# A change to a kernel

A Trainium2 kernel in raw Bass. Each change is traced through the code before it is run; then its result is given, and at the end why.

## The inputs

From the reference program:

~~~python
D_MODEL = 1024
BATCH = 1
SEQ = 512
DEPTH = 2
RW_HEADS = 8
RW_HEAD_DIM = 64
RW_WIDTH = RW_HEADS * RW_HEAD_DIM
RW_DECAY_RANK = 64
RW_ICLR_RANK = 64
RW_GATE_RANK = 128
RW_COLS = 3 * RW_WIDTH + RW_DECAY_RANK + RW_ICLR_RANK + RW_GATE_RANK
RW_GN_EPS = 64e-5
RET_HEADS = 4
RET_QK_DIM = 64
RET_V_DIM = 128
RET_QK_WIDTH = RET_HEADS * RET_QK_DIM
RET_V_WIDTH = RET_HEADS * RET_V_DIM
RET_COLS = 2 * RET_QK_WIDTH + 2 * RET_V_WIDTH
RET_CHUNK = 128
ROPE_BASE = 10000.0
SG_GROUPS = 4
SG_CHUNK = 128
SG_WIDTH = 512
SG_GROUP_DIM = SG_WIDTH // SG_GROUPS
SG_COLS = 2 * SG_WIDTH
N_BRANCH = 3
BRANCH_WIDTH = 512
GATE_COLS = N_BRANCH * D_MODEL
IN_COLS = RW_COLS + RET_COLS + SG_COLS + GATE_COLS
D_FF = 2816
CONV_WIDTH = 3
EPS = 1e-6
DEPTH_2 = 1
MEM_LEN = 256
HEAD_DIM = 64
CONV_CH = D_MODEL // 4
ATTN_HEADS = (3 * D_MODEL // 4) // HEAD_DIM
ATTN_WIDTH = ATTN_HEADS * HEAD_DIM
MIX_WIDTH = CONV_CH + ATTN_WIDTH
IN_WIDTH = 2 * CONV_CH + 3 * ATTN_WIDTH
MEM_HEADS = 4
def setup_inputs(seed=0):
    out = dict(first_inputs(seed))
    for name, value in second_inputs(seed + 1).items():
        if name != "x":
            out[name + "_2"] = value
    return out
def setup_inputs(seed=0):
    import zlib
    import numpy as np
    out = dict(_drawn_inputs(seed))
    spreads = {}
    factors = {'rw_w_up': 8.0,
     'rw_a0': 2.961,
     'rw_k_k': 3.79,
     'rw_k_a': 2.928,
     'rw_lnx_g': 2.936,
     'sg_ln_g': 3.261,
     'sg_ln_b': 5.347,
     'conv_ln_g_2': 3.464,
     'conv_ln_b_2': 4.935,
     'conv_out_g_2': 4.209,
     'xattn_norm_g_2': 8.0,
     'mem_norm_g_2': 8.0,
     'b_group_2': 26.408,
     'b_router_2': 58.08,
     'final_norm_g_2': 7.918,
     'moe_norm_g_2': 8.0}
    for name, (base, spread) in spreads.items():
        noise = np.random.default_rng([zlib.crc32(name.encode()), seed]).standard_normal(out[name].shape)
        drawn = base * np.exp(spread * noise) if base else spread * noise
        out[name] = __import__('jax').numpy.asarray(drawn.astype(out[name].dtype))
    for name, factor in factors.items():
        out[name] = (out[name] * factor).astype(out[name].dtype)
    return out
~~~

## The kernel

This version passes the check below. Parts that the changes do not touch are left out, as marked.

~~~python
from contextlib import ExitStack
import numpy as np
import concourse.bass as bass
from concourse import mybir
F32 = mybir.dt.float32
F32R = mybir.dt.float32r
ALU = mybir.AluOpType
ACT = mybir.ActivationFunctionType
AX = mybir.AxisListType
P = 128
D = 1024
S = 512
# ... lines 13 to 15 left out
RW_T = 14
PAIRS = RW_W // P
C = 64
# ... lines 19 to 23 left out
DECAY = float(np.exp(-0.5))
RET_HEADS = 4
SG_GROUPS = 4
# ... lines 27 to 40 left out
LCOLS = {}
_n = 0
for _name, _k in (("mu", 14), ("w0", 4), ("a0", 4), ("k_k", 4), ("k_a", 4), ("r_k", 4),
                  ("lnx_g", 4), ("lnx_b", 4), ("norm2_g", 8)):
    LCOLS[_name] = (_n, _n + _k)
# ... lines 46 to 70 left out
def next_cols(T, sync, which):
    sync.dma_start(T.lc[:, :], pick(T.dram["layer_cols"], which)).then_inc(T.sems["next"]["cols"], 16)
# ... lines 73 to 83 left out
def rsqrt(act, sem, before, out, sums, scale, eps):
    act.activation(out, sums, ACT.Ln, bias=eps, scale=scale).then_inc(sem, 1)
    act.wait_ge(sem, before + 1)
    act.activation(out, out, ACT.Exp, scale=-0.5).then_inc(sem, 1)
FRONT_CHUNKS = 17
FRONT_SEMS = ("w_full*2 w_hi w_lo done half took*2 clock mean_ready "
              "ret_loaded masks_loaded rotated swapped*4 scored decayed summed squared sq_summed rooted ret_done "
# ... lines 91 to 97 stand in the diff
        def at(home, skip, name, *shape, dt=F32):
            return over(nc, home + skip * 1024, "front_" + name, *shape, dt=dt)
        y_sg, y_rw, p, alpha, runs, beta, bonus, spare = homes
        self.early_hi = at(p, 0, "early_hi", KD, S, dt=F32R)
        early_lo = at(p, 16, "early_lo_a", 4, S, dt=F32R), at(y_sg, 0, "early_lo_b", 4, S, dt=F32R)
        scaled = at(runs, 0, "scaled_a", 4, S), at(beta, 0, "scaled_b", 4, S)
        self.early_lo = lambda k: early_lo[k // 4][:, k % 4, :]
        self.scaled = lambda k: scaled[k // 4][:, k % 4, :]
        self.r = at(spare, 16, "r", S)
        self.qk, self.g = at(alpha, 0, "qk", 4, S), at(runs, 0, "g", 4, S)
        self.vt, self.decay = at(spare, 0, "vt", 4, S), at(y_rw, 0, "decay", RET_HEADS, S)
        self.cossin, self.ret_tmp = at(spare, 8, "cossin", 2, S), at(spare, 12, "ret_tmp", 2, S)
        self.sc, self.rstd = at(spare, 16, "sc", 4, S), at(spare, 24, "rstd", S)
        self.swapped = at(spare, 18, "swapped", 4, S)
# ... lines 112 to 117 stand in the diff
        self.sq, self.rk = at(spare, 18, "sq", 2, S), over(nc, T.w_home + (12 + KD) * 256 * 4, "front_rk", 2, S)
FRONT_ORDER = (0, 1, 2, 3, 4, 5, 6, 9, 10, 11, 12, 13, 14, 15, 16, 7, 8)
TOKEN_CHUNKS = (2, 3, 7, 8)
RW_FIRST, U_FIRST = 18, 30
def token_chunk(c):
    return c in TOKEN_CHUNKS
def front_tile(n):
    return n if n < RW_FIRST else (4, 0, 5, 1, 6, 2, 7, 3, 8, 9, 10, 11)[n - RW_FIRST]
def front_phase(nc, T, f, stale, weights, layer, R, homes, y_ret, y_sg):
    p, nxt = R.p, T.sems["next"]
    jobs, half = 2 * FRONT_CHUNKS, KD // 2
    col = lambda name, j: T.lc[:, LCOLS[name][0] + j:LCOLS[name][0] + j + 1]
    B = FrontWork(nc, T, homes)
    qk, vt, g, u, v = B.qk, B.vt, B.g, y_sg, B.v
    def h_parts(n):
        if Z_JOBS <= n < EARLY_JOBS:
            return (lambda k: B.early_hi[:, k, :]), B.early_lo
        return (lambda k: T.h_hi[:, k, :]), (lambda k: T.h_lo[:, k, :])
    with ExitStack() as ctx:
        def part(name, *shape, dt=F32):
            return ctx.enter_context(nc.sbuf_tensor(f"front_{name}", [P, *shape], dt))
# ... lines 139 to 144 stand in the diff
            if token_chunk(c):
                return T.w[:, s, t * half * 256:(t + 1) * half * 256].rearrange("p (k c) -> p k c", k=half)
            return T.w[:, s, 0:KD * 256].rearrange("p (k c) -> p k c", k=KD)[:, :, t * P:t * P + P]
        def split(w, c, t):
# ... lines 149 to 154 left out
        def _(sync):
# ... lines 156 to 158 left out
            sync.dma_start(R.masks[:, :, :], T.dram["rmask"]).then_inc(f["masks_loaded"], 16)
# ... lines 160 to 165 left out
            for c in range(2, FRONT_CHUNKS):
                sync.wait_ge(f["w_lo"], 2 * (c - 2) + 2)
                sync.dma_start(T.w[:, c % 2, 0:KD * 256], weights(FRONT_ORDER[c])).then_inc(f["w_full"][c % 2], 16)
                if c in (2, 3):
                    for t in range(2):
                        sync.wait_ge(f["took"][t], c - 1)
                        swap_halves(sync, B.swapped[:, 2 * (c - 2) + t, :], qk[:, 2 * (c - 2) + t, :],
                                    f["swapped"][2 * (c - 2) + t])
                if c == 10:
                    sync.wait_ge(f["ret_done"], RET_HEADS)
                    sync.dma_start(B.up[:, :], R.up()[:, 0, :]).then_inc(f["prep_loaded"], 16)
# ... lines 177 to 181 left out
        def _(pool):
# ... lines 183 to 192 left out
            def grow(j):
                pool.wait_ge(f["run_ready"], 2 * j + 2)
                pool.wait_ge(f["rk_ready"], j + 1)
                nc.gpsimd.tensor_tensor(p[:, 4 + j, :], p[:, 4 + j, :], B.w[:, j, :], ALU.mult)
                nc.gpsimd.tensor_tensor(by_chunk(p[:, j, :]), by_chunk(p[:, j, :]), R.runs[:, j, :, 1:C + 1],
                                        ALU.mult).then_inc(f["grown"], 1)
            nc.gpsimd.memset(mean128[:, :], 1.0 / P).then_inc(f["mean_ready"], 1)
            for n in range(jobs):
                low(n)
                if n in (21, 22, 23, 24):
# ... lines 203 to 208 stand in the diff
                c, t = n // 2, n % 2
                pe.wait_ge(f["w_hi"], n + 1)
                hi, lo = split(w_hi, c, t), split(w_lo, c, t)
                h_hi, h_lo = h_parts(n)
                if n == Z_JOBS:
                    pe.wait_ge(f["early_hi"], KD)
                    pe.wait_ge(f["early_lo"], KD)
                for m in range(4):
                    bank = T.ps[m // 2][:, (m % 2) * 256:(m % 2) * 256 + 256]
                    if t == 0 and m % 2 == 0:
                        pe.wait_ge(f["took"][m // 2], c)
# ... lines 220 to 229 left out
            def feature_job(n):
                c, t = n // 2, n % 2
                pe.wait_ge(f["took"][t], c)
                pe.wait_ge(f["w_hi"], n + 1)
                h_hi, h_lo = h_parts(n)
                if n == EARLY_JOBS:
                    pe.wait_ge(f["copied_hi"], KD)
                    pe.wait_ge(f["copied_lo"], KD)
# ... lines 238 to 253 left out
            def values(h):
                if h == 0:
                    for t in range(2):
                        pe.wait_ge(f["took"][t], 4)
# ... lines 258 to 270 left out
            def mix(group):
                if group == 0:
                    pe.wait_ge(f["w_masked"], 1)
                    pe.wait_ge(f["normed"], 4)
                for m in range(4):
                    mm = nc.tensor.matmul(T.ps[2 + group][:, m * P:m * P + P], v[:, m, group * P:group * P + P],
                                          B.wsT[:, group * P:group * P + P], start=True, stop=True)
                mm.then_inc(f["mixed"], 1)
            def decay_and_rate(j):
# ... lines 280 to 284 left out
                else:
                    pe.wait_ge(f["decay_ready"], j)
                    pe.wait_ge(f["rate_ready"], j)
# ... lines 288 to 291 left out
            def sum_kk(j):
                if j:
                    pe.wait_ge(f["guarded"], j)
                else:
                    pe.wait_ge(f["decay_ready"], PAIRS)
                    pe.wait_ge(f["rate_ready"], PAIRS)
                pe.wait_ge(f["kk_squared"], j + 1)
                nc.tensor.matmul(T.ps[6][:, :], T.head_ones[:, :], B.sq[:, j % 2, :], start=True, stop=True).then_inc(
                    f["kk_summed"], 1)
            def sum_rk(j):
                if j:
                    pe.wait_ge(f["rk_taken"], j)
                pe.wait_ge(f["rk_ready"], j + 1)
# ... lines 305 to 327 left out
        def _(act):
            def high(n):
# ... lines 330 to 334 left out
                nc.scalar.copy(split(w_hi, c, t), raw(c, t)).then_inc(f["w_hi"], 1)
            def high_h(ks):
                for k in ks:
                    act.wait_ge(f["h_scaled"], k + 1)
                    nc.scalar.copy(B.early_hi[:, k, :], B.scaled(k)).then_inc(f["early_hi"], 1)
            def keep_high_h(ks):
                act.wait_ge(f["done"], Z_JOBS)
                for k in ks:
                    act.wait_ge(f["early_hi"], k + 1)
                    nc.scalar.copy(T.h_hi[:, k, :], B.early_hi[:, k, :].bitcast(F32)).then_inc(f["copied_hi"], 1)
            def take_tokens(n, b):
# ... lines 346 to 353 left out
                return nc.scalar.copy(out, bank)
            def take(n):
                c, bank = n // 2, T.ps[n % 2][:, :]
                if c < 2:
                    return nc.scalar.copy(qk[:, n, :], bank)
                if c < 6:
# ... lines 360 to 366 stand in the diff
            def root(h):
                act.wait_ge(f["sq_summed"], h + 1)
                if h:
                    act.wait_ge(f["ret_done"], h)
                rsqrt(act, f["rooted"], 2 * h, B.rstd[:, :], T.ps[7][:, :], 1.0, T.eps(EPS))
            def low_rank():
                act.wait_ge(f["shifted"], 2)
# ... lines 374 to 376 left out
            def decay_and_rate(j):
                act.wait_ge(f["decay_summed"], j + 1)
                nc.scalar.activation(B.w[:, j, :], T.ps[6][:, :], ACT.Sigmoid, bias=col("w0", j)).then_inc(
                    f["decay_ready"], 1)
                act.wait_ge(f["rate_summed"], j + 1)
                nc.scalar.activation(B.a[:, j, :], T.ps[7][:, :], ACT.Sigmoid, bias=col("a0", j)).then_inc(
                    f["rate_ready"], 1)
            def grow(j):
                act.wait_ge(f["scanned"], j + 1)
                nc.scalar.activation(R.runs[:, j, :, 1:C + 1], by_chunk(B.w[:, j, :]), ACT.Exp,
                                     scale=-DECAY).then_inc(f["run_ready"], 1)
                nc.scalar.activation(B.w[:, j, :], B.w[:, j, :], ACT.Exp, scale=DECAY).then_inc(f["run_ready"], 1)
# ... lines 389 to 392 left out
            def root_kk(j):
                act.wait_ge(f["guarded"], j + 1)
                norm = B.norm[:, j % 2, :]
                nc.scalar.activation(norm, norm, ACT.Ln, scale=2.0 ** 17).then_inc(f["kk_rooted"], 1)
                act.wait_ge(f["kk_rooted"], 2 * j + 1)
                nc.scalar.activation(norm, norm, ACT.Exp, scale=-0.5, bias=T.half_17ln2[:, :]).then_inc(
                    f["kk_rooted"], 1)
            def take_rk(j):
                if j == 0:
                    act.wait_ge(f["mixed"], SG_GROUPS)
                act.wait_ge(f["rk_summed"], j + 1)
                nc.scalar.copy(R.bonus[:, j, :], T.ps[7][:, :]).then_inc(f["rk_taken"], 1)
            high(0)
            high(1)
            rsqrt(act, f["r_rooted"], 0, B.r[:, :], T.ps[6][:, :], 1.0 / D, T.eps(EPS))
            for n in range(jobs):
                c, t = n // 2, n % 2
                if n == 8:
                    act.wait_ge(f["early_lo"], KD)
                if token_chunk(c) and t == 1:
                    act.wait_ge(f["half"], TOKEN_CHUNKS.index(c) + 1)
                    take_tokens(n, 0).then_inc(f["took"][0], 1)
# ... lines 415 to 417 left out
                if token_chunk(c):
                    if t == 1:
                        take_tokens(n, 1).then_inc(f["took"][1], 1)
                else:
                    take(n).then_inc(f["took"][t], 1)
# ... lines 423 to 432 left out
                if n == 18:
                    root_tokens()
                if n in (19, 20, 21, 22):
                    decay_and_rate(n - 19)
# ... lines 437 to 442 stand in the diff
                    take_rk((n - 25) // 2)
        @block.vector
        def _(dve):
            link = Chain(dve, f["clock"])
            def rotate(t):
# ... lines 448 to 451 left out
                dve.sem_inc(f["rotated"], 1)
# ... lines 453 to 460 left out
            def head_out(h):
                dve.wait_ge(f["rooted"], 2 * h + 2)
                link(nc.vector.tensor_tensor(B.ret_tmp[:, 0, :], T.ps[6][:, :], B.rstd[:, :], ALU.mult))
                dve.wait_ge(f["took"][h % 2], 5 + h // 2)
                nc.vector.tensor_tensor(y_ret[:, h, :], B.ret_tmp[:, 0, :], g[:, h, :], ALU.mult).then_inc(
                    f["ret_done"], 1)
            def shift(t, n, d):
                dve.wait_ge(f["took"][n % 2], n // 2 + 1)
                nc.vector.tensor_tensor(d[:, 1:S], p[:, t, 0:S - 1], p[:, t, 1:S], ALU.subtract)
                link(nc.vector.tensor_scalar(d[:, 0:1], p[:, t, 0:1], -1.0, None, ALU.mult))
                nc.vector.scalar_tensor_tensor(out=p[:, t, :], in0=d, scalar=col("mu", t), in1=p[:, t, :],
# ... lines 472 to 477 stand in the diff
                link(nc.vector.bn_stats(stats[:, m, :], v[:, m, :]))
                nc.vector.bn_aggr(mv[:, m, :], stats[:, m, :]).then_inc(f["stats"], 1)
            def centre(m):
                dve.wait_ge(f["sg_rooted"], 2)
                nc.vector.tensor_scalar(v[:, m, :], v[:, m, :], mv[:, m, 0:1], sg_rstd[:, m:m + 1], ALU.subtract,
                                        ALU.mult).then_inc(f["centred"], 1)
            def mix_tmp(group):
# ... lines 485 to 493 stand in the diff
                nc.vector.tensor_tensor(y_sg[:, group, :], mix_tmp(group), u[:, group, :], ALU.mult)
            def scan(j):
                dve.wait_ge(f["decay_ready"], j + 1)
# ... lines 497 to 514 stand in the diff
                                               op0=ALU.mult, op1=ALU.mult).then_inc(f["rk_ready"], 1)
            def guard(j):
                dve.wait_ge(f["kk_summed"], j + 1)
# ... lines 518 to 532 stand in the diff
                dve.wait_ge(f["r_rooted"], 2)
                for k in range(KD):
                    nc.vector.scalar_tensor_tensor(out=B.scaled(k), in0=T.xT[:, k, :], scalar=T.ng[:, k:k + 1],
                                                   in1=B.r[:, :], op0=ALU.mult, op1=ALU.mult).then_inc(
                                                       f["h_scaled"], 1)
            def scale_tables():
                dve.wait_ge(f["ret_loaded"], 32)
                for e in range(2):
                    nc.vector.tensor_tensor(B.cossin[:, e, :], B.cossin[:, e, :], B.r[:, :], ALU.mult).then_inc(
                        f["tables_scaled"], 1)
                dve.wait_ge(f["tables_scaled"], 2)
            def low_h():
                for k in range(KD):
                    dve.wait_ge(f["early_hi"], k + 1)
                    nc.vector.tensor_tensor(B.early_lo(k), B.scaled(k), B.early_hi[:, k, :].bitcast(F32),
                                            ALU.subtract).then_inc(f["early_lo"], 1)
            def keep_low_h():
                dve.wait_ge(f["done"], Z_JOBS)
                dve.wait_ge(f["early_lo"], KD)
                for k in range(KD):
                    nc.vector.tensor_copy(T.h_lo[:, k, :], B.early_lo(k).bitcast(F32)).then_inc(f["copied_lo"], 1)
            shifts = []
            scale_h()
# ... lines 556 to 563 stand in the diff
            for t in range(4):
                rotate(t)
            for h in range(RET_HEADS):
                decays(h)
                if h == 3:
                    shift(12, 12, B.sg_tmp[:, 0, :])
                    shift(13, 13, B.sg_tmp[:, 1, :])
                head_out(h)
            dve.wait_ge(f["ret_done"], RET_HEADS)
            link(nc.vector.memset(R.runs[:, :, :, 0:1], 1.0))
# ... lines 574 to 577 left out
                centre(m)
            scan(0)
            keys(0)
            scan(1)
# ... lines 582 to 606 stand in the diff
    def sb(kb, name, *shape):
        return over(nc, home + kb * 1024, "rec_" + name, *shape)
    def own_buffers(X, units):
        X.LT, X.X, X.XT, X.T1, X.BT0, X.BT1 = (units(n) for n in "LT X XT T1 BT0 BT1".split())
# ... lines 611 to 613 left out
    spare = iter(range(12))
    weights = T.w.rearrange("p s c -> p (s c)")
    def in_weights(_):
        i = next(spare)
# ... lines 618 to 621 left out
    rmask = R.masks
# ... lines 623 to 629 left out
    for c in range(NCH // 4):
        with nc.Block() as block:
# ... lines 632 to 639 left out
            def _(act):
                for s, B in enumerate(sets):
                    for n, t in enumerate((B.bT, B.kT, B.vT)):
                        act.wait_ge(pre[s]["turned"], n + 1)
                        nc.scalar.copy(flat(t[:, :, :]), T.ps[4 * s + n][:, :]).then_inc(
                            pre[s]["turned_taken"], 1)
                for lev in range(LEVELS):
                    for s, B in enumerate(sets):
                        act.wait_ge(pre[s]["t1_done"], lev + 1)
                        nc.scalar.copy(flat(B.T1[:, :, :]), T.ps[4 * s + 3][:, :]).then_inc(
# ... lines 650 to 695 left out
            def _(pe):
                for s, B in enumerate(sets):
# ... lines 698 to 700 left out
                    beta, kappa, alpha, rho = (of_tokens(t) for t in (R.beta, R.kappa, R.alpha, R.rho))
                    value = of_tokens(R.p[:, 8:12, :])
# ... lines 703 to 708 left out
                    product(3, beta, alpha)
                    for bank, src in enumerate((beta, kappa, value)):
# ... lines 711 to 716 left out
                    product(1, kappa, alpha)
                    pe.wait_ge(pre[s]["turned_taken"], 3)
                    product(2, beta, rho)
# ... lines 720 to 743 left out
        with nc.Block() as block:
# ... lines 745 to 749 left out
            def _(pe):
                for n, B, first, bank in steps:
# ... lines 752 to 759 left out
                    own = lambda t: (lambda q, j: t[q, first + j, :])
# ... lines 761 to 767 left out
                    add(right, tokens(R.alpha), shared_by_chunks(M), False, True).then_inc(rec["right_done"], 1)
# ... lines 769 to 771 left out
                    add(y, shared_by_chunks(M), tokens(R.rho), True, False)
# ... lines 773 to 777 left out
            def _(act):
                for n, B, first, bank in steps:
                    right, u, change, y = T.ps[bank:bank + 4]
                    act.wait_ge(rec["right_done"], n + 1)
                    nc.scalar.copy(flat(Rs[:, :, :]), right[:, 0:PAIRS * C]).then_inc(rec["right_taken"], 1)
# ... lines 783 to 785 left out
                    nc.scalar.copy(R.y[:, :, chunk_tokens(4 * c + n)], y[:, 0:PAIRS * C].rearrange(
                        "p (j t) -> p j t", j=PAIRS)).then_inc(rec["y_taken"], 1)
            @block.vector
            def _(dve):
                for n, B, first, bank in steps:
# ... lines 791 to 796 left out
                    nc.vector.tensor_tensor(M[:, :, :], M[:, :, :],
                                            R.runs[:, :, 4 * c + n, C:C + 1].to_broadcast([P, PAIRS, C]),
# ... lines 799 to 804 left out
BACK_ORDER = (1, 2, 0)
# ... lines 806 to 817 left out
def back_fetch(T, sems, layer):
    def fetch(sync, c):
        s, full = c % 2, sems["w_full"][c % 2]
        if c < 12:
            part = pick(T.dram["w_merge"], layer, 4 * BACK_ORDER[c // 4] + c % 4)
            sync.dma_start(T.merge_first[:, :] if c == 0 else T.w[:, s, 0:12 * 256], part).then_inc(full, 16)
# ... lines 824 to 834 left out
class BackWork:
    def __init__(self, nc, home):
        def at(skip, name, *shape, dt=F32):
            return over(nc, home + int(skip * 1024), "back_" + name, *shape, dt=dt)
        self.y_hi, self.y_lo = at(24, "y_hi", 12, S, dt=F32R), at(0, "y_lo", 12, S, dt=F32R)
        self.merged, self.m_lo = at(52, "merged", KD, S), at(52, "m_lo", KD, S, dt=F32R)
        self.sq, self.up, self.rstd = at(70, "sq", PAIRS, S), at(86, "up", RW_W), at(124, "rstd", PAIRS, S)
# ... lines 842 to 847 left out
def back_phase(nc, T, f, stale, layer, R, y_ret, y_sg, home, gain):
    B = BackWork(nc, home)
# ... lines 850 to 852 left out
    col = lambda name, j: T.lc[:, LCOLS[name][0] + j:LCOLS[name][0] + j + 1]
    fetch = back_fetch(T, f, layer)
    nxt = T.sems["next"]
    y_rw = R.y
    y = [part[:, k, :] for part in (y_ret, y_sg, y_rw) for k in range(4)]
# ... lines 858 to 879 left out
    with nc.Block() as block:
        @block.sync
        def _(sync):
            clear(sync, stale)
            clear(sync, nxt)
            sync.dma_start(B.up[:, :], R.up()[:, 1, :]).then_inc(f["loaded"], 16)
# ... lines 886 to 912 left out
        def _(pe):
# ... lines 914 to 940 left out
            def variances():
                for j in range(PAIRS):
                    pe.wait_ge(f["squared"], j + 1)
                    nc.tensor.matmul(T.ps[4 + j][:, :], T.head_ones[:, :], B.sq[:, j, :], start=True,
                                     stop=True).then_inc(f["var_done"], 1)
            def out_gates():
                pe.wait_ge(f["loaded"], 16)
                pe.wait_ge(f["rooted"], PAIRS)
                for j in range(PAIRS):
                    nc.tensor.matmul(T.ps[4 + j][:, :], B.up[:, j * P:j * P + P], R.p[:, 13, :], start=True,
                                     stop=True).then_inc(f["gate_done"], 1)
            def sum_squares(x, first):
                nc.tensor.matmul(T.ps[6][:, :], T.ones[:, :], x, start=first, stop=not first).then_inc(f["x_summed"], 1)
# ... lines 954 to 1039 left out
        def _(act):
            def high(n):
                if n < BACK_JOBS:
                    c = back_chunk(n)
                    act.wait_ge(f["w_full"][c % 2], back_loaded(c))
                    nc.scalar.copy(split(B.w_hi, n), raw(n)).then_inc(f["w_hi"], 1)
            def high_y(tiles):
                for k in range(tiles.start, tiles.stop):
                    nc.scalar.copy(B.y_hi[:, k, :], y[k]).then_inc(f["y_hi"], 1)
            def squares():
                for j in range(PAIRS):
                    act.wait_ge(f["centred"], j + 1)
                    nc.scalar.activation(B.sq[:, j, :], y_rw[:, j, :], ACT.Square).then_inc(f["squared"], 1)
            def roots():
                for j in range(PAIRS):
                    act.wait_ge(f["var_done"], j + 1)
                    nc.scalar.activation(B.rstd[:, j, :], T.ps[4 + j][:, :], ACT.Ln, bias=T.eps(GN_EPS),
                                         scale=1.0 / 64).then_inc(f["rooted"], 1)
                for j in range(PAIRS):
                    act.wait_ge(f["rooted"], j + 1)
                    nc.scalar.activation(B.rstd[:, j, :], B.rstd[:, j, :], ACT.Exp, scale=-0.5).then_inc(f["rooted"], 1)
            def high_m(m):
                act.wait_ge(f["added"], 16 + m + 1)
                nc.scalar.copy(B.m_hi[:, m, :], B.merged[:, m, :]).then_inc(f["m_hi"], 1)
            def square_x(m, n):
# ... lines 1065 to 1069 left out
                nc.scalar.activation(B.x_sq[:, m % 2, :], xT[:, m, :], ACT.Square).then_inc(f["x_squared"], 1)
            def high_u(m):
                act.wait_ge(f["x_added"], m + 1)
                nc.scalar.activation(h_hi[:, m, :], xT[:, m, :], ACT.Identity, scale=gain[:, m:m + 1]).then_inc(
# ... lines 1074 to 1105 left out
            for j in range(FT):
                s = j % 2
                for t in range(2):
# ... lines 1109 to 1113 left out
                    nc.scalar.activation(B.conv[:, 2 * s + t, :], B.un[:, 2 * s + t, :], ACT.Identity,
                                         bias=B.taps[:, j, 4 * t + 3:4 * t + 4],
                                         scale=B.taps[:, j, 4 * t + 2:4 * t + 3]).then_inc(
# ... lines 1117 to 1119 left out
            for m in range(KD):
# ... lines 1121 to 1126 left out
                nc.scalar.activation(h_hi[:, m, :], xT[:, m, :], ACT.Identity, scale=T.ng[:, m:m + 1]).then_inc(
# ... lines 1128 to 1130 left out
        def _(dve):
# ... lines 1132 to 1172 left out
            def add_square(m, n):
                dve.wait_ge(f["x_squared"], n + 1)
                first = B.x_sq[:, 0, :] if m == 1 else B.sq_sum
                if m > 1:
                    dve.wait_ge(f["sq_added"], m - 1 + (KD - 2) * (n > m))
                nc.vector.tensor_tensor(B.sq_sum, first, B.x_sq[:, m % 2, :], ALU.add).then_inc(f["sq_added"], 1)
# ... lines 1179 to 1240 left out
def swap_halves(sync, out, x, sem):
    for first in range(0, P, 32):
        other = first ^ 32
        sync.dma_start(out[first:first + 32], x[other:other + 32]).then_inc(sem, 16)
# ... lines 1245 to 1256 left out
    T = Named()
    T.dram = dram
    T.xT = sb("xT", KD, S)
    T.hT_home = next_home(nc)
    T.hT = sb("hT", KD, S)
    T.w_home = next_home(nc)
    T.w = sb("w", 2, 12 * 256)
    T.ident, T.head_ones, T.ones = sb("ident", P), sb("head_ones", P), sb("ones", P)
    T.lc, T.scalars, T.g2 = sb("layer_cols", NLCOL), sb("scalars", 4), sb("gains2", NGCOL)
    T.ng = sb("next_gain", KD)
    T.eps = lambda e: T.scalars[:, (EPS, GN_EPS, LN_EPS).index(e):][:, 0:1]
    T.half_17ln2 = T.scalars[:, 3:4]
    T.ps = [ctx.enter_context(nc.psum_tensor(f"bank{i}", [P, 512], F32)) for i in range(8)]
# ... lines 1270 to 1273 left out
    T.h_hi = over(nc, T.hT_home, "h_hi", KD, S, dt=F32R)
    T.h_lo = ctx.enter_context(nc.sbuf_tensor(f"h_lo_{nc.next_id()}", [P, KD, S], F32R))
    T.ng2 = over(nc, next_home(nc) + 133 * 1024, "next_gains", 2 * KD)
# ... lines 1277 to 1280 left out
def start_phase(nc, T, sems):
    with nc.sbuf_tensor([P, KD, S], F32) as sq, nc.Block() as block:
# ... lines 1283 to 1296 left out
        def _(pool):
            nc.gpsimd.memset(T.ones[:, :], 1.0).then_inc(sems["ones_ready"], 1)
            for k in range(1, KD, 2):
                pool.wait_ge(sems["x_full"][k], 16)
                nc.gpsimd.tensor_tensor(sq[:, k, :], T.xT[:, k, :], T.xT[:, k, :], ALU.mult).then_inc(
                    sems["squared_pool"], 1)
        @block.scalar
        def _(act):
            act.wait_ge(sems["gains_made"], 1)
            for k in range(KD):
                act.wait_ge(sems["x_full"][k], 16)
                nc.scalar.activation(T.h_hi[:, k, :], T.xT[:, k, :], ACT.Identity, scale=T.ng[:, k:k + 1]).then_inc(
                    sems["z_hi"], 1)
                if k % 2 == 0:
                    nc.scalar.activation(sq[:, k, :], T.xT[:, k, :], ACT.Square).then_inc(sems["squared_act"], 1)
# ... lines 1312 to 1330 left out
def layers(nc, ctx, T):
# ... lines 1332 to 1339 left out
    with nc.Fori(0, DEPTH) as layer:
        gain = lambda name: T.lc[:, LCOLS[name][0]:LCOLS[name][1]]
        w_in = lambda c: pick(d["w_in"], layer, c)
        with ExitStack() as rw:
# ... lines 1344 to 1347 left out
            y_ret, y_sg, y_rw = (keep(n, 4, S) for n in ("y_ret", "y_sg", "y_rw"))
            R = Named()
# ... lines 1350 to 1359 left out
            with nc.sbuf_tensor("front_spare", [P, 28 * 256], F32):
                front_phase(nc, T, front, stale, w_in, layer, R, (*homes[1:8], rest), y_ret, y_sg)
            rwkv_chunk_phases(nc, T, pre, rec, R, homes[0], lambda sync: back_fetch(T, back, layer)(sync, 0))
            with nc.sbuf_tensor("back_rest", [P, 47 * 256], F32):
                back_phase(nc, T, back, rec, layer, R, y_ret, y_sg, homes[0], gain("norm2_g"))
    T.after_layers = back
# ... lines 1366 to 1389 left out
        def at(skip, name, *shape, dt=F32):
            return over(nc, home + int(skip * 1024), "mid_" + name, *shape, dt=dt)
# ... lines 1392 to 1400 left out
        self.r, self.r1, self.sq = at(127, "r", S), at(129, "r1", S), at(131, "sq", S)
# ... lines 1402 to 1416 left out
        def at(skip, name, *shape, dt=F32):
            return over(nc, home + int(skip * 1024), "moe_" + name, *shape, dt=dt)
# ... lines 1419 to 1424 left out
        self.xg, self.sq, self.sq_sum = at(112, "xg", 2, S), at(116, "sq", 2, S), at(120, "sq_sum", S)
# ... lines 1426 to 1428 left out
        self.wr, self.bias, self.iota = then("wr", KD, G + E), then("bias", G + E), then("iota", E)
        self.before, self.slots = then("before", P), then("slots", SLOTS)
# ... lines 1431 to 1453 left out
def mid_phase(nc, T, f, stale, home, M, moe):
    B = MidWork(nc, T, home)
# ... lines 1456 to 1487 left out
    with nc.Block() as block:
        @block.sync
        def _(sync):
# ... lines 1491 to 1498 left out
            for c in range(2, MID_CHUNKS):
                sync.wait_ge(f["w_lo"], 2 * (c - 2) + 2)
                fetch(c)
                for n in (2 * c - 4, 2 * c - 3):
                    if n in TURNED:
                        i = TURNED.index(n)
                        sync.wait_ge(f["took"][n % 2], n // 2 + 1)
# ... lines 1506 to 1521 left out
        def _(pool):
# ... lines 1523 to 1526 left out
            def add_tile(k):
                pool.wait_ge(f["sq_ready"], k + 1)
                if k == 0:
                    nc.gpsimd.tensor_copy(M.sq_sum[:, :], M.sq[:, 0, :]).then_inc(f["sq_added"], 1)
                else:
                    pool.wait_ge(f["sq_added"], k)
                    nc.gpsimd.tensor_tensor(M.sq_sum[:, :], M.sq_sum[:, :], M.sq[:, k % 2, :], ALU.add).then_inc(
# ... lines 1534 to 1539 left out
            def add_squares(g):
                pool.wait_ge(f["a_squared"], g + 1)
                nc.gpsimd.tensor_tensor(B.a_sum[:, :], B.a_sum[:, :], B.sq[:, :], ALU.add).then_inc(f["a_added"], 1)
# ... lines 1543 to 1554 left out
        def _(pe):
            def columns(n, bank, hi, lo, ks, start, stop):
                first, last = ks[0], ks[-1]
# ... lines 1558 to 1565 left out
            def feature_job(n, hi, lo, width=S, hook=None, late_hook=None):
                c, t = n // 2, n % 2
                bank = T.ps[t][:, 0:width]
                pe.wait_ge(f["took"][t], c)
# ... lines 1570 to 1590 left out
            def tokens_job(n, tiles, hi_of, lo_of):
# ... lines 1592 to 1594 left out
                for m in range(tiles):
                    b, o = (m // 2, m % 2) if tiles == 4 else (m, 0)
                    bank = T.ps[b][:, o * 256:o * 256 + 256]
                    if t == 0 and o == 0:
                        pe.wait_ge(f["took"][b], c)
# ... lines 1600 to 1608 left out
            def out_job(n):
                t = n % 2
                hi, lo = (lambda k: T.h_hi[:, k, :]), (lambda k: T.h_lo[:, k, :])
                pe.wait_ge(f["took"][t], n // 2)
# ... lines 1613 to 1621 left out
                columns(n, T.ps[2 + t][:, :], hi, lo, range(2), True, True).then_inc(f["done"], 1)
# ... lines 1623 to 1671 left out
            def values(g):
# ... lines 1673 to 1679 left out
                for b in range(2):
                    pe.wait_ge(f["took"][b], V_JOBS[g // 2] // 2 + 1)
# ... lines 1682 to 1717 left out
            def cross_scores(h):
                first = 2 + 2 * (h % 2)
                pe.wait_ge(f["took"][1], CROSS // 2 + h + 1)
                pe.wait_ge(f["took"][0], CROSS // 2 + h + 1)
# ... lines 1722 to 1811 left out
            def out_part(n, ks):
                c, t = n // 2, n % 2
                if ks[0] == 0:
                    pe.wait_ge(f["took"][t], c)
# ... lines 1816 to 1861 left out
            def turn_root():
                pe.wait_ge(f["r_rooted"], 2)
                pe.wait_ge(f["took"][0], MID_CHUNKS)
# ... lines 1865 to 1868 left out
            def rank():
                pe.wait_ge(f["chosen_ready"], 1)
                pe.wait_ge(f["took"][1], MID_CHUNKS)
# ... lines 1872 to 1897 left out
        def _(act):
# ... lines 1899 to 1908 left out
            def take(n):
# ... lines 1910 to 1915 left out
                elif n in V_JOBS:
# ... lines 1917 to 1919 left out
                    for m in range(4):
                        ins = nc.scalar.activation(B.v[:, m, 256 * x:256 * x + 256],
                                                   T.ps[m // 2][:, (m % 2) * 256:(m % 2) * 256 + 256], ACT.Identity,
                                                   scale=B.r_col[:, m:m + 1])
                        if m % 2:
                            ins.then_inc(f["took"][m // 2], 1)
                elif MEM_V <= n < OUT_2 and t == 1:
                    x = (n - MEM_V) // 2
                    for m in range(2):
                        nc.scalar.activation(B.mem_v[:, m, 256 * x:256 * x + 256], T.ps[m][:, 0:256], ACT.Identity,
                                             scale=B.rm_col[:, m:m + 1]).then_inc(f["took"][m], 1)
# ... lines 1931 to 1937 left out
            def split_mem():
                act.wait_ge(f["mem_loaded"], 16)
                for k in range(KD):
                    nc.scalar.activation(B.mem_hi[:, k, :], B.mem[:, k, :], ACT.Identity,
                                         scale=gain("mem_norm_g_2", k)).then_inc(f["mem_hi"], 1)
# ... lines 1943 to 1955 left out
            def put(g):
# ... lines 1957 to 1959 left out
                else:
                    nc.scalar.activation(T.h_hi[:, 2 + g, :], T.ps[6][:, :], ACT.Identity,
                                         scale=gain("attn_out_g_2", g)).then_inc(f["a_hi"], 1)
# ... lines 1963 to 1966 left out
            def early_a():
                for g in range(3):
                    nc.scalar.activation(T.h_hi[:, 2 + g, :], B.a[:, g, :], ACT.Identity,
                                         scale=gain("attn_out_g_2", g)).then_inc(f["a_hi"], 1)
# ... lines 1971 to 1984 left out
            def weigh_tile(k):
                act.wait_ge(f["took"][k % 2], (CROSS_OUT + k) // 2 + 1)
                if k < last:
# ... lines 1988 to 1990 left out
                    nc.scalar.activation(M.xg[:, k % 2, :], xT[:, k, :], ACT.Identity,
                                         scale=gain("moe_norm_g_2", k)).then_inc(f["xg_ready"], 1)
# ... lines 1993 to 1995 left out
            def high_tile(k):
                act.wait_ge(f["tile_turned"], k + 1)
                nc.scalar.copy(M.tile(M.h_hi, k), T.ps[2 + k % 3][:, :].rearrange("p (m c) -> p m c", m=4)).then_inc(
# ... lines 1999 to 2003 left out
            for n in range(MID_JOBS):
# ... lines 2005 to 2063 left out
                if OUT_2 <= n < CROSS:
                    k = n - OUT_2
                    act.wait_ge(f["x_added"], k + 1)
                    nc.scalar.activation(B.zx_hi[:, k, :], xT[:, k, :], ACT.Identity,
                                         scale=gain("xattn_norm_g_2", k)).then_inc(f["zx_hi"], 1)
# ... lines 2069 to 2098 left out
            rsqrt(nc.scalar, f["r_rooted"], 0, M.r_row[0:1, :], T.ps[5][0:1, :], 1.0 / D, T.eps(EPS)[0:1, :])
# ... lines 2100 to 2258 left out
                dve.sem_inc(f["took"][t], 1)
# ... lines 2260 to 2425 left out
def experts_phase(nc, T, sems, stale, M, quads, first_quad, first=False):
# ... lines 2427 to 2431 left out
    with nc.Block() as block:
# ... lines 2433 to 2438 left out
        def in_loop(eng, n, first=0):
# ... lines 2440 to 2610 left out
        def _(act):
# ... lines 2612 to 2617 left out
            def silu(g, s, b):
                act.wait_ge(sems["up_done"], g + 2)
                nc.scalar.activation(sil[:, :], up_banks[0][:, :], ACT.Silu,
                                     scale=slot_gate[:, s, 2 * b + 1:2 * b + 2]).then_inc(sems["silu_done"], 1)
# ... lines 2622 to 2631 left out
            for q, s, more in quads_and_more(act):
                for b in range(2):
# ... lines 2634 to 2642 left out
                    for half in range(2):
# ... lines 2644 to 2646 left out
                        nc.scalar.activation(y_hi[:, 512 * half:512 * half + 512], y_banks[half][:, :], ACT.Identity,
                                             scale=slot_gate[:, s, 2 * b:2 * b + 1]).then_inc(sems["y_hi"], 1)
# ... lines 2649 to 2788 left out
        T = shared(nc, ctx, dram)
        T.sems = shared_sems(nc, ctx)
# ... lines 2791 to 2803 left out
def shape_constants():
    f4 = np.float32
    s = np.arange(P)
    head, tok, col = s // C, (s % C)[:, None], np.arange(C)[None, :]
# ... lines 2808 to 2833 left out
def layout(a):
# ... lines 2835 to 2849 left out
    first = np.arange(RW_T, RW_T + 20)
# ... lines 2851 to 2895 left out
def kernel(**inputs):
# ... lines 2897 to 2900 left out
    dram = {name[3:]: nc.dram_tensor(name, a.shape, mybir.dt.from_np(a.dtype), kind="ExternalInput").ap()
# ... lines 2902 to 2906 left out
~~~

## The check

Each version is built for the chip and then run in the instruction-level simulator with its race detector on. The run must end, and the outputs must be finite and agree with the reference within bounds. A version can fail by a data race, a semaphore race, a deadlock, NaN or inf, wrong values, a read of memory that it has not written, or a refusal by the build. The simulator fills memory that was never written with NaN and refuses most reads of bytes that still belong to an earlier tile.

## Change 1, to the kernel above

~~~diff
--- before.py
+++ after.py
@@ -91,7 +91,7 @@
               "sg_loaded w_masked stats sg_shifted sg_rooted normed mixed centred scaled "
               "prep_loaded shifted low_ready decay_summed rate_summed decay_ready rate_ready scanned run_ready grown "
               "kk_squared kk_summed guarded kk_rooted rk_ready rk_summed rk_taken "
-              "r_rooted h_scaled tables_scaled early_hi early_lo copied_hi copied_lo")
+              "r_rooted h_scaled tables_scaled early_hi early_lo copied_hi copied_lo blended biased")
 Z_JOBS, EARLY_JOBS = 4, 12
 class FrontWork:
     def __init__(self, nc, T, homes):
@@ -112,6 +112,7 @@
         self.v, self.rows, self.wsT = at(beta, 0, "v", 4, S), at(bonus, 0, "rows", 2, S), at(bonus, 6, "wsT", S)
         self.mix_bias = at(spare, 12, "mix_bias", S)
         self.causal, self.sg_tmp = at(spare, 26, "causal", S), over(nc, T.w_home + KD * 256 * 4, "front_sg_tmp", 2, S)
+        self.blend = at(spare, 26, "blend", S)
         self.w, self.a = at(spare, 0, "w", PAIRS, S), at(y_rw, 0, "a", PAIRS, S)
         self.tmp, self.norm = at(spare, 8, "tmp", 2, S), at(spare, 22, "norm", 2, S)
         self.up, self.chunk_start = at(spare, 14, "up", RW_W), at(spare, 16, "chunk_start", S)
@@ -139,6 +140,7 @@
         w_hi, w_lo = part("w_hi", 2, KD, P, dt=F32R), part("w_lo", 2, KD, P, dt=F32R)
         stats, mv, sg_rstd = part("stats", 4, 6), part("mv", 4, 2), part("sg_rstd", 4)
         one_less_ka, mean128 = part("one_less_ka", 4), part("mean128", P)
+        one_less_mu = part("one_less_mu", 12)
         block = ctx.enter_context(nc.Block())
         def raw(c, t):
             s = c % 2
@@ -203,6 +205,11 @@
                     scale_tokens(n - 21)
                 if n in (26, 28, 30, 32):
                     grow((n - 26) // 2)
+            for group in range(2):
+                n = U_FIRST + group
+                pool.wait_ge(f["took"][n % 2], n // 2 + 1)
+                pool.wait_ge(f["biased"], group + 1)
+                nc.gpsimd.tensor_tensor(y_sg[:, group, :], B.sg_tmp[:, group, :], u[:, group, :], ALU.mult)
         @block.tensor
         def _(pe):
             def tokens_job(n):
@@ -360,7 +367,25 @@
                     return nc.scalar.activation(g[:, n - 8, :], bank, ACT.Silu)
                 if n >= U_FIRST:
                     return nc.scalar.activation(u[:, n - U_FIRST, :], bank, ACT.Gelu)
-                return nc.scalar.copy(p[:, front_tile(n), :], bank)
+                t = front_tile(n)
+                if n < RW_FIRST:
+                    return nc.scalar.copy(p[:, t, :], bank)
+                act.wait_ge(f["shifted"], max(2, n - RW_FIRST + 1))
+                nc.scalar.activation(p[:, t, :], bank, ACT.Identity, scale=one_less_mu[:, t:t + 1])
+                return nc.scalar.copy(B.tmp[:, n % 2, :], bank)
+            def blend(j):
+                act.wait_ge(f["shifted"], 2 * j + 3)
+                k = p[:, 4 + j, :]
+                nc.scalar.activation(R.alpha[:, j, :], k, ACT.Identity, scale=col("k_k", j))
+                if j >= 2:
+                    act.wait_ge(f["kk_summed"], j - 1)
+                nc.scalar.activation(B.sq[:, j % 2, :], k, ACT.Square, scale=col("k_k", j)).then_inc(
+                    f["kk_squared"], 1)
+                if j:
+                    act.wait_ge(f["rk_ready"], j)
+                act.wait_ge(f["rate_ready"], j + 1)
+                nc.scalar.activation(B.blend[:, :], B.a[:, j, :], ACT.Identity, scale=col("k_a", j),
+                                     bias=one_less_ka[:, j:j + 1]).then_inc(f["blended"], 1)
             def square(h):
                 act.wait_ge(f["summed"], h + 1)
                 nc.scalar.activation(B.ret_tmp[:, 1, :], T.ps[6][:, :], ACT.Square).then_inc(f["squared"], 1)
@@ -437,6 +462,8 @@
                 if n in (22, 23):
                     grow(2 * (n - 22))
                     grow(2 * (n - 22) + 1)
+                if n in (19, 21, 23, 25):
+                    blend((n - 19) // 2)
                 if n in (24, 26, 28, 30):
                     root_kk((n - 24) // 2)
                 if n in (25, 27, 29, 31):
@@ -472,6 +499,12 @@
                                                op0=ALU.mult, op1=ALU.add).then_inc(f["shifted"], 1)
                 shifts.append(t)
                 dve.wait_ge(f["shifted"], len(shifts))
+            def shift_taken(n):
+                t = front_tile(n)
+                dve.wait_ge(f["took"][n % 2], n // 2 + 1)
+                nc.vector.scalar_tensor_tensor(out=p[:, t, 1:S], in0=B.tmp[:, n % 2, 0:S - 1], scalar=col("mu", t),
+                                               in1=p[:, t, 1:S], op0=ALU.mult, op1=ALU.add).then_inc(f["shifted"], 1)
+                shifts.append(t)
             def measure(m):
                 if m % 2 == 0:
                     dve.wait_ge(f["took"][m // 2], TOKEN_CHUNKS[3] + 1)
@@ -485,9 +518,12 @@
                 return (B.sg_tmp, B.tmp)[group // 2][:, group % 2, :]
             def bias_group(group):
                 dve.wait_ge(f["mixed"], group + 1)
+                if group == 2:
+                    dve.wait_ge(f["shifted"], len(shifts))
                 bias = B.mix_bias[:, group * P:group * P + P].unsqueeze(1).to_broadcast([P, 4, P])
                 link(nc.vector.tensor_tensor(mix_tmp(group).rearrange("p (m i) -> p m i", m=4),
                                              T.ps[2 + group][:, :].rearrange("p (m i) -> p m i", m=4), bias, ALU.add))
+                dve.sem_inc(f["biased"], 1)
             def gate_group(group):
                 n = U_FIRST + group
                 dve.wait_ge(f["took"][n % 2], n // 2 + 1)
@@ -497,18 +533,12 @@
                 nc.vector.tensor_tensor_scan(B.w[:, j, :], B.chunk_start[:, :], B.w[:, j, :], 0.0, ALU.mult,
                                              ALU.add).then_inc(f["scanned"], 1)
             def keys(j):
-                shift(4 + j, RW_FIRST + 2 * j, B.tmp[:, 0, :])
-                shift(j, RW_FIRST + 1 + 2 * j, B.tmp[:, 1, :])
-                r, k, kk = p[:, j, :], p[:, 4 + j, :], R.alpha[:, j, :]
-                link(nc.vector.tensor_scalar(kk, k, col("k_k", j), None, ALU.mult))
-                if j >= 2:
-                    dve.wait_ge(f["kk_summed"], j - 1)
-                nc.vector.tensor_tensor(B.sq[:, j % 2, :], kk, kk, ALU.mult).then_inc(f["kk_squared"], 1)
-                dve.wait_ge(f["rate_ready"], j + 1)
-                d = B.tmp[:, 0, :]
-                link(nc.vector.tensor_scalar(d, B.a[:, j, :], col("k_a", j), one_less_ka[:, j:j + 1], ALU.mult,
-                                             ALU.add))
-                link(nc.vector.tensor_tensor(k, k, d, ALU.mult))
+                shift_taken(RW_FIRST + 2 * j)
+                shift_taken(RW_FIRST + 1 + 2 * j)
+                r, k = p[:, j, :], p[:, 4 + j, :]
+                dve.wait_ge(f["blended"], j + 1)
+                dve.wait_ge(f["shifted"], len(shifts))
+                link(nc.vector.tensor_tensor(k, k, B.blend[:, :], ALU.mult))
                 if j >= 2:
                     dve.wait_ge(f["rk_summed"], j - 1)
                 nc.vector.scalar_tensor_tensor(out=B.rk[:, j % 2, :], in0=r, scalar=col("r_k", j), in1=k,
@@ -518,15 +548,16 @@
                 nc.vector.tensor_scalar(B.norm[:, j % 2, :], T.ps[6][:, :], 1e-24, None, ALU.max).then_inc(
                     f["guarded"], 1)
             def betas(j):
-                kk, d = R.alpha[:, j, :], B.tmp[:, 0, :]
+                kk, beta = R.alpha[:, j, :], R.beta[:, j, :]
                 dve.wait_ge(f["kk_rooted"], 2 * j + 2)
                 link(nc.vector.tensor_tensor(kk, kk, B.norm[:, j % 2, :], ALU.mult))
-                link(nc.vector.tensor_tensor(d, kk, B.a[:, j, :], ALU.mult))
+                link(nc.vector.tensor_tensor(beta, kk, B.a[:, j, :], ALU.mult))
                 dve.wait_ge(f["run_ready"], 2 * j + 2)
-                nc.vector.tensor_tensor(R.beta[:, j, :], d, B.w[:, j, :], ALU.mult)
+                nc.vector.tensor_tensor(beta, beta, B.w[:, j, :], ALU.mult)
                 link(nc.vector.tensor_tensor(by_chunk(kk), by_chunk(kk), R.runs[:, j, :, 0:C], ALU.mult))
             def bonus(j):
-                shift(8 + j, RW_FIRST + 8 + j, B.tmp[:, 1, :])
+                shift_taken(RW_FIRST + 8 + j)
+                dve.wait_ge(f["shifted"], len(shifts))
                 dve.wait_ge(f["rk_taken"], j + 1)
                 link(nc.vector.tensor_tensor(R.bonus[:, j, :], R.bonus[:, j, :], p[:, 8 + j, :], ALU.mult))
             def scale_h():
@@ -556,8 +587,9 @@
             low_h()
             scale_tables()
             dve.wait_ge(nxt["cols"], 16)
-            link(nc.vector.tensor_scalar(one_less_ka[:, :], T.lc[:, LCOLS["k_a"][0]:LCOLS["k_a"][1]], -1.0, 1.0,
-                                         ALU.mult, ALU.add))
+            for out, first, count in ((one_less_ka, "k_a", 4), (one_less_mu, "mu", 12)):
+                columns = T.lc[:, LCOLS[first][0]:LCOLS[first][0] + count]
+                link(nc.vector.tensor_scalar(out[:, :], columns, -1.0, 1.0, ALU.mult, ALU.add))
             dve.wait_ge(f["sg_loaded"], 48)
             nc.vector.tensor_tensor(B.wsT[:, :], B.wsT[:, :], B.causal[:, :], ALU.mult).then_inc(f["w_masked"], 1)
             keep_low_h()
@@ -582,25 +614,27 @@
             scan(2)
             keys(1)
             scan(3)
+            keys(2)
             guard(0)
-            keys(2)
+            keys(3)
+            guard(1)
             dve.wait_ge(f["mixed"], SG_GROUPS)
             betas(0)
-            guard(1)
-            keys(3)
+            bias_group(0)
+            bias_group(1)
+            bonus(0)
             betas(1)
+            bonus(1)
             guard(2)
-            bonus(0)
             betas(2)
+            bonus(2)
             guard(3)
-            bonus(1)
-            bonus(2)
             betas(3)
             bonus(3)
-            for group in range(SG_GROUPS):
-                bias_group(group)
-            for group in range(SG_GROUPS):
-                gate_group(group)
+            bias_group(2)
+            bias_group(3)
+            gate_group(2)
+            gate_group(3)
 def rwkv_chunk_phases(nc, T, pre, rec, R, home, fetch_first):
     U = 2 * PAIRS
     heads = (slice(0, C), slice(C, 2 * C))
~~~

### Trace

1. Hunks in order.
 - `FRONT_SEMS` gains `blended` and `biased`.
 - `B.blend` is at spare 26..28 KiB, the bytes of `causal`.
 - `one_less_mu` is new, [P, 12] (48 bytes a partition).
 - Pool gates groups 0 and 1 after its job loop.
 - `take` for jobs 18..29 writes a scaled copy into `p` and a raw copy into `B.tmp[n % 2]`.
 - `blend(j)` is new on ACT at n = 19, 21, 23, 25. It writes `R.alpha`, `B.sq` and `B.blend`.
 - `shift_taken` replaces `shift` for these tiles.
 - `bias_group` increments `biased`.
 - `keys`, `betas` and `bonus` are rewritten.
 - `one_less_mu` is computed beside `one_less_ka`.
 - The DVE tail is reordered.

2. Arithmetic of the shift. The old form was `p + mu*(prev - p)`, with column 0 equal to `p - mu*p`. The new form has ACT write `(1-mu)*p` to every column, then DVE adds `mu * tmp[0:S-1]` into columns 1..S-1. Column 0 is `(1-mu)*p`. These agree. `front_tile` gives tiles 0..11, within the 12 columns of `one_less_mu`.

3. Is `B.tmp[n % 2]` free when `take(n)` writes it? `shifted` reaches 2 from tiles 12 and 13, then gains one per `shift_taken`, issued in job order 18, 19, 20, and so on.
 - n = 18 and 19 wait for 2.
 - n = 20 waits for 3, so job 18 has been consumed.
 - n = 24 waits for 7, so jobs 18..22 are done.
 - n = 29 waits for 12, so job 27 is done.
 The parity slot is always free. Before job 18 the bytes at spare 8..12 held `cossin`; its visible DVE users, the scaling and `rotate`, precede `shift(12)`, so `shifted` >= 2 covers them.

4. Does DVE read `p` before ACT finishes it? The scaled copy carries no increment, but the raw copy after it increments `took`. The Trainium skill describes ScalarE's queue as strict FIFO, and the increment belongs to the later engine instruction. `shift_taken` waits `took[n % 2] >= n // 2 + 1`, which covers both writes.

5. `blend(j)`: `shifted >= 2*j + 3` means the key tile of job 18 + 2j is shifted (j = 0: 3; j = 3: 9). `B.sq[j % 2]` is guarded by `kk_summed >= j - 1`, exactly the wait removed from `keys`. `rate_ready >= j + 1` moved with it. `B.blend` is single, and `rk_ready >= j` for j > 0 means `keys(j-1)` has read it. DVE overwrites `k` only after `blended >= j + 1`, and ACT reads `k` earlier in its own queue. Values: `Square(k_k*k)` is `kk` squared, and `a*k_a + (1 - k_a)` matches the old `d`.

6. Overlays. `blend` on `causal`: DVE reads `causal` for `w_masked` long before `shifted` reaches 3, which ACT requires. `alpha` on `qk`: retention has ended by then, because `keys(0)` comes after `ret_done >= RET_HEADS`. `sq` on `sc` and `swapped` is covered likewise. `R.beta` on `v`: `betas(0)` still follows `mixed >= SG_GROUPS`, so PE has read `v`. 26 + 2 = 28 KiB equals the declared `front_spare`.

7. Can the new ACT waits deadlock?
 - n = 18: `take(18)` needs tiles 12 and 13 shifted, which sits after `head_out(2)`. The schedule of `root` on ACT is left out. `root_tokens` at n = 18 shows that the normalisation belongs at or before that trip, but the exact place of `root(2)` is not shown.
 - n = 19: `decay_and_rate(0)` precedes `blend(0)`; DVE does `scan(0)`, then `shift_taken(18)`, so 3 is reached.
 - n = 21: `take` needs 4, given by `shift_taken(19)`. `decay_and_rate(2)` is queued before `blend(1)`, so `scan(2)` passes and `keys(1)` supplies 5.
 - n = 23: `take` needs 6. `grow(3)` needs `scan(3)`, after `keys(1)`. `blend(2)` needs `shifted` 7, `rk_ready` 2 and `kk_summed` 1.

8. The last of these needs PE to reach `sum_kk(0)` while ACT is in trip 23. Its inputs exist: `decay_ready` and `rate_ready` are 4 after trip 22, and `kk_squared` is 1. PE can pass jobs whose `took` came from trips up to 23. The PE placement is left out. Likewise `guard(0)` now follows `keys(2)`, which needs `rk_summed >= 1`, while ACT waits in `root_kk(0)` at n = 24; `sum_rk(0)` needs only `rk_ready` 1 and its place on PE. No cycle appears in the printed lines.

9. Later trips.
 - n = 25: `blend(3)` needs `kk_summed` 2, hence `guarded` 1, which `guard(0)` gives after `keys(2)`; then `take_rk(0)` runs.
 - n = 26: `root_kk(1)` needs `guard(1)`, after `keys(3)`, which needs `rk_summed` 2; `sum_rk(1)` waits `rk_taken` 1, already queued at 25.
 - n = 28: `take` needs 11, supplied by `bonus(0)`, whose waits (`kk_rooted` 2, `mixed` 4) are met by 24 and by the mix. Then `root_kk(2)` needs `guard(2)`, after `bonus(1)`, whose `rk_taken` 2 came at 27.
 - n = 29: `take` needs 12, the first act of `bonus(1)`.
 - n = 30: `root_kk(3)` needs `guard(3)`, after `bonus(2)`, whose `rk_taken` 3 came at 29.
 The chain always moves.

10. `bias_group(0)` and `(1)` run early into `sg_tmp`. Its shift use ended with `dve.wait_ge(f["shifted"], len(shifts))`, and banks 2 and 3 are complete through `mixed` 4. Where `mix_bias` is filled is left out; the move from the end to after `betas(0)` rests on that. Groups 2 and 3 write `B.tmp` only after `shifted >= 14`, closing the last raw read.

11. Pool gating. `biased` is incremented after a linked add, and each group waits `group + 1`. `u` aliases `y_sg`, so the product is in place, after `took[0] >= 16` and `took[1] >= 16`, which the GELU writes of jobs 30 and 31 supply. Operands are SBUF, legal for GpSimd. The final write has no increment; its consumer is in a later block.

12. `betas` and `grow`. `beta = kk*a` is linked before the in-place multiply by `w`, and the following update writes `kk`, not `beta`. Pool `grow(j)` overwrites `p` after `rk_ready >= j + 1`, which follows ACT's reads through `blended`.

13. Weighing. The riskiest new access is ACT's write of `B.tmp` ahead of DVE, closed by `act.wait_ge(f["shifted"], max(2, n - RW_FIRST + 1))`. The remaining doubt is the hidden PE placement of `sum_kk` and `sum_rk`, which could make a hang, and the fill of `mix_bias`. No printed line shows a fault, so a pass is forecast.

Verdict before the run: it passes the check (chance of passing: 75 in 100).

### Result

The version passed the check. It also gave the right result on a Trainium2 chip.

## Why change 1 passed

A near version failed with a data race:

~~~text
RaceCondition: Single-core race (core 0)
READ(front_a_232_233) without proper synchronization with prior op WRITE(front_a_232_233) which is Activation instruction #92, but this READ is only synchronized with Activation instructions through #91.
Prior Instruction I-1975 : ACT Activation wait:S[front_rate_summed]>=1 out=[dt.float32@front_a_232_233_set:[[2048, 128], [1, 512]]] in=[dt.float32@bank7_set:[[512, 128], [1, 512]], dt.float32@layer_cols_set+18:[[50, 128], [1, 1]], 1, 0] func=ActivationFunctionType.Sigmoid  update:S[front_rate_ready]++1
[cut]
~~~

From that version to this one:

~~~diff
--- before.py
+++ after.py
@@ -384,4 +384,5 @@
                 if j:
                     act.wait_ge(f["rk_ready"], j)
+                act.wait_ge(f["rate_ready"], j + 1)
                 nc.scalar.activation(B.blend[:, :], B.a[:, j, :], ACT.Identity, scale=col("k_a", j),
                                      bias=one_less_ka[:, j:j + 1]).then_inc(f["blended"], 1)
~~~

The easiest break is a same-engine read-after-write that the change creates. In the old `keys`, DVE read `B.a` after its own `rate_ready` wait. Now `blend(j)` on ACT reads `B.a[:, j, :]`, which ACT itself wrote through the Sigmoid of `decay_and_rate(j)`. At n = 19 both run in the same trip, for j = 0. The line `act.wait_ge(f["rate_ready"], j + 1)` makes ACT wait for that write to complete.

The near version lacks exactly that line. Its message names the write to `front_a` by Activation #92, with bias at `layer_cols_set+18`, the first `a0` column, so j = 0, and it says the read is synchronized only through #91. The reading instruction is cut; it is likely the Identity activation into `B.blend`. The #91 bound is likely the decay Sigmoid, which DVE's `scan(0)` awaited before supplying `shifted` 3.

The rule comes from the message: ACT's program order does not order the read after its own earlier write. The Trainium skill agrees: on trn2, with no semaphore between, a ScalarE accumulator output used as the next op's `scale` was read stale. In the earlier kernel, `dve.wait_ge(f["rate_ready"], j + 1)` protected the read across engines. Whether the near version reads stale data on a chip: not run.

The trace in hindsight. Step 5 decided it only in part: it records that `rate_ready` moved, but not that ACT now reads its own write, the hazard the near run shows. Step 13 named `B.tmp` as riskiest instead.

Step 8, "`kk_squared` is 1": at trip 23 it is 2, since `blend(0)` and `blend(1)` ran at 19 and 21; `sum_kk(0)` needs 1 either way. Step 9, "`bonus(0)`, whose waits (`kk_rooted` 2, `mixed` 4)": `kk_rooted` 2 is in `betas(0)` and `mixed` 4 in the line before it; `bonus(0)` waits on `took`, `shifted` and `rk_taken`.

Step 8's PE placement, including "`sum_rk(0)` needs only", and step 10's `mix_bias` fill rested on left-out lines. The pass settles both in the simulator: no hang and no race there.

To carry over. When work moves onto the engine that produced its input, keep a semaphore wait that covers that producer, or an explicit drain, before the read. Here `blend` on ACT needs `rate_ready` although ACT itself wrote `B.a`.
